# A change to a kernel

A Trainium2 kernel in Tile. Each change is traced through the code before it is run; then its result is given, and at the end why.

## The inputs

From the reference program:

~~~python
D_MODEL = 1024
BATCH = 1
SEQ = 512
DEPTH = 2
CHUNK = 64
D_RWKV = D_MODEL // 2
HEAD_SIZE = 64
N_HEADS = D_RWKV // HEAD_SIZE
D_DECAY_LORA = max(32, int(round(1.8 * D_MODEL ** 0.5 / 32)) * 32)
D_AAA_LORA = max(32, int(round(1.8 * D_MODEL ** 0.5 / 32)) * 32)
D_MV_LORA = max(32, int(round(0.7 * D_MODEL ** 0.5 / 32)) * 32)
D_GATE_LORA = max(32, int(round(0.6 * D_MODEL ** 0.8 / 32)) * 32)
D_POOL = D_MODEL // 2
POOL_WINDOWS = (2, 4, 8, 16)
N_POOL_GROUPS = len(POOL_WINDOWS)
POOL_GROUP = D_POOL // N_POOL_GROUPS
D_FF = ((8 * D_MODEL // 3 + 255) // 256) * 256
N_SHIFT = 3 * D_RWKV + D_DECAY_LORA + D_AAA_LORA + D_GATE_LORA
N_IN = N_SHIFT + D_POOL + 2 * D_MODEL
N_MOD = 6 * D_MODEL
EPS_RMS = 1e-6
EPS_GN = 64e-5
kernel_name = "hybrid_rwkv7_multipool_adaln_trunk"
_drawn_inputs = setup_inputs
def setup_inputs(seed: int = 0) -> dict:
    key = jax.random.key(seed)
    ks = iter(jax.random.split(key, 32))
    f32 = jnp.float32
    def nrm(shape, s):
        return jax.random.normal(next(ks), shape, f32) * s
    def uni(shape, lo, hi):
        return jax.random.uniform(next(ks), shape, f32, lo, hi)
    L, Lv = DEPTH, DEPTH - 1
    return {
        "x": nrm((BATCH, SEQ, D_MODEL), 1.0),
        "c": nrm((BATCH, D_MODEL), 1.0),
        "ada_w": nrm((L, D_MODEL, N_MOD), 0.5 * D_MODEL ** -0.5),
        "ada_b": nrm((L, N_MOD), 0.1),
        "norm1_g": 1.0 + nrm((L, D_MODEL), 0.1),
        "w_in": nrm((L, D_MODEL, N_IN), D_MODEL ** -0.5),
        "v_down": nrm((Lv, D_MODEL, D_MV_LORA), D_MODEL ** -0.5),
        "mu_shift": uni((L, N_SHIFT), 0.0, 1.0),
        "mu_v": uni((Lv, D_MV_LORA), 0.0, 1.0),
        "w0": uni((L, D_RWKV), -6.0, -1.0),
        "w_up": nrm((L, D_DECAY_LORA, D_RWKV), 0.5 * D_DECAY_LORA ** -0.5),
        "a0": nrm((L, D_RWKV), 0.1),
        "a_up": nrm((L, D_AAA_LORA, D_RWKV), 0.5 * D_AAA_LORA ** -0.5),
        "v0": nrm((Lv, D_RWKV), 0.1),
        "v_up": nrm((Lv, D_MV_LORA, D_RWKV), 0.5 * D_MV_LORA ** -0.5),
        "g_up": nrm((L, D_GATE_LORA, D_RWKV), D_GATE_LORA ** -0.5),
        "k_k": 0.85 + nrm((L, D_RWKV), 0.05),
        "k_a": 1.0 + nrm((L, D_RWKV), 0.05),
        "r_k": nrm((L, N_HEADS, HEAD_SIZE), 0.1),
        "lnx_g": 1.0 + nrm((L, D_RWKV), 0.1),
        "lnx_b": nrm((L, D_RWKV), 0.02),
        "pool_w": nrm((L, N_POOL_GROUPS, POOL_GROUP, POOL_GROUP), POOL_GROUP ** -0.5),
        "pool_scale": 1.0 + nrm((L, D_POOL), 0.1),
        "proj_a": nrm((L, D_RWKV, D_MODEL), D_RWKV ** -0.5),
        "proj_b": nrm((L, D_POOL, D_MODEL), D_POOL ** -0.5),
        "w_out": nrm((L, D_MODEL, D_MODEL), D_MODEL ** -0.5),
        "norm2_g": 1.0 + nrm((L, D_MODEL), 0.1),
        "w_gu": nrm((L, D_MODEL, 2 * D_FF), D_MODEL ** -0.5),
        "w_down": nrm((L, D_FF, D_MODEL), D_FF ** -0.5),
        "final_g": 1.0 + nrm((D_MODEL,), 0.1),
    }
def setup_inputs(seed=0):
    import zlib
    import numpy as np
    out = dict(_drawn_inputs(seed))
    spreads = {}
    factors = {'v_down': 2.925,
     'mu_v': 6.544,
     'w_up': 8.0,
     'a0': 8.0,
     'v0': 8.0,
     'v_up': 2.981,
     'k_k': 5.308,
     'k_a': 5.143,
     'lnx_g': 4.264,
     'lnx_b': 8.0}
    for name, (base, spread) in spreads.items():
        noise = np.random.default_rng([zlib.crc32(name.encode()), seed]).standard_normal(out[name].shape)
        drawn = base * np.exp(spread * noise) if base else spread * noise
        out[name] = __import__('jax').numpy.asarray(drawn.astype(out[name].dtype))
    for name, factor in factors.items():
        out[name] = (out[name] * factor).astype(out[name].dtype)
    return out
~~~

## The kernel

This version passes the check below. Parts that the changes do not touch are left out, as marked.

~~~python
import itertools
import math
from contextlib import ExitStack
import numpy as np
import concourse.bacc as bacc
import concourse.bass as bass
import concourse.tile as tile
from concourse import mybir
from concourse.bass_utils import run_bass_kernel_spmd
F32 = mybir.dt.float32
F32R = mybir.dt.float32r
AF = mybir.ActivationFunctionType
ALU = mybir.AluOpType
PSUM = bass.MemoryType.PSUM
DRAM = bass.MemoryType.DRAM
P = 128
D = 1024
S = 512
L = 2
KC = D // P
FF = 2816
FC = FF // P
NJ = 4
C = 64
NC_ = S // C
N_SHIFT = 1824
N_POOL = 512
WINDOWS = (2, 4, 8, 16)
PAD = 16
DECAY = math.exp(-0.5)
EPS_RMS = 1e-6
EPS_GN = 64e-5
O_R, O_K, O_V, O_WL, O_GL = 0, 512, 1024, 1536, 1664
LORA, GL, GV, POOL0, KRV0, GATE0 = 0, 1, 2, 3, 7, 19
N_CH = 35
COLS = {}
def _layout():
    at = 0
    for l in range(L):
        for name, n in (
            ("ada_b", 48), ("norm1_g", 8), ("mu", 15), ("w0", 4), ("a0", 4), ("v0", 4),
            ("k_k", 4), ("k_a", 4), ("r_k", 4), ("lnx_g", 4), ("lnx_b", 4),
            ("pool_scale", 4), ("norm2_g", 8),
        ):
            COLS[name, l] = at
            at += n
    COLS["final_g"] = at
    return at + 8
N_COLS = _layout()
PARS = [(0, slice(0, C), slice(C, P)), (1, slice(C, P), slice(0, C))]
SOME = (1, 1)
NORM = (16, 4)
EARLY = (5, 6, 4, 4)
HEAD = (2, 3, 0)
SLOT = (
    (5, 0, 1), (1, 0, 1), (1, 0, 0), (3, 0, 0), (3, 0, 0),
    (2, 0, 0), (3, 0, 1), (0, 1, 0), (0, 1, 0), (6, 1, 0),
)
SOLVE = (51, 2)
CHAIN = (1, 2, 1, 1)
ALL = slice(0, S)
HALVES = (slice(0, S // 2), slice(S // 2, S))
CST = {"ident": (0, 128), "block": (128, 128), "mask": (256, 128), "reset": (384, 512), "count": (896, 64)}
N_CST = 960
def constants():
    cst = np.zeros((P, N_CST), np.float32)
    p = np.arange(P)
    cst[:, 0:128] = np.eye(P)
    cst[:, 128:256] = (p[:, None] // C) == (p[None, :] // C)
    s, t = (p % C)[:, None], np.arange(C)[None, :]
    cst[:, 256:320] = s < t
    cst[:, 320:384] = s <= t
    cst[:, 384:896] = (np.arange(S) % C != 0)[None, :]
    for g, w in enumerate(WINDOWS):
        cst[:, 896 + 16 * g : 912 + 16 * g] = (1.0 / np.minimum(np.arange(1, 17), w))[None, :]
    return cst
class Trunk:
    def __init__(self, ctx, tc, a, out):
        self.ctx, self.tc, self.nc, self.a, self.out = ctx, tc, tc.nc, a, out
        self.pinned, self.last = False, None
        nc = self.nc
        pool = lambda **k: ctx.enter_context(self.pool(**k))
        self.const = pool(name="const", bufs=1)
        self.wraw = pool(name="wraw", bufs=4)
        self.whl = pool(name="whl", bufs=2)
        self.hp = pool(name="hp", bufs=1)
        self.psum = pool(name="psum", bufs=4, space=PSUM)
        self.dram = pool(name="dram", bufs=1, space=DRAM)
        self.cst = self.const.tile([P, N_CST], F32, name="cst")
        self.cols = self.const.tile([P, N_COLS], F32, name="cols")
        self.ones = self.const.tile([P, P], F32, name="ones")
        self.blockr = self.const.tile([P, P], F32R, name="blockr")
        self.mean = self.const.tile([P, 1], F32, name="mean")
        self.eps = self.const.tile([P, 2], F32, name="eps")
        self.mods = [self.const.tile([P, 48], F32, name=f"mods{l}") for l in range(L)]
        self.gsc = [self.const.tile([P, 16], F32, name=f"gsc{l}") for l in range(L)]
        self.omm = [self.const.tile([P, 15], F32, name=f"omm{l}") for l in range(L)]
        self.omka = [self.const.tile([P, 4], F32, name=f"omka{l}") for l in range(L)]
        self.xs = [self.dram.tile([P, S], F32, name=f"xs{k}") for k in range(KC)]
        self.vf = [self.dram.tile([P, S], F32, name=f"vf{j}") for j in range(NJ)]
    def pool(self, **k):
        if "space" in k:
            return self.tc.tile_pool(**k)
        return self.tc.tile_pool(reuse_waits="tile", **k)
    def c(self, name):
        at, n = CST[name]
        return self.cst[:, at : at + n]
    def col(self, key, i, rows=slice(0, P)):
        at = COLS[key] + i
        return self.cols[rows, at : at + 1]
    def acc(self):
        return self.psum.tile([P, S], F32, tag="acc", name="acc")
    def m(self):
        return self.psum.tile([P, S], F32, tag="m", name="m")
    def weights(self, src, engine=None, pool=None):
        nc = self.nc
        raw = self.wraw.tile([P, 1024], F32, tag="raw", name="raw")
        nc.sync.dma_start(raw, src)
        hi = (pool or self.whl).tile([P, 1024], F32R, tag="whi", name="whi")
        lo = (pool or self.whl).tile([P, 1024], F32R, tag="wlo", name="wlo")
        nc.scalar.copy(hi, raw)
        (engine or nc.vector).tensor_tensor(lo, raw, hi.bitcast(F32), ALU.subtract)
        return hi, lo
    def weights_in(self, l, i, engine=None, pool=None):
        if i != GV:
            return self.weights(self.a["w_in"][l, i], engine, pool)
        nc = self.nc
        raw = self.wraw.tile([P, 1024], F32, tag="raw", name="raw")
        nc.sync.dma_start(raw, self.a["w_in"][l, i])
        both = (pool or self.whl).tile([P, 1024], F32R, tag="whi", name="whi")
        cut = lambda t, at: t.rearrange("p (k n) -> p k n", n=P)[:, :, at : at + C]
        nc.scalar.copy(cut(both, 0), cut(raw, 0))
        (engine or nc.vector).tensor_tensor(cut(both, C), cut(raw, C), cut(both, 0).bitcast(F32), ALU.subtract)
        return both, None
    def mm(self, *args, transpose=False, **k):
        tensor = self.nc.tensor
        i = (tensor.transpose if transpose else tensor.matmul)(*args, **k).ins
        if self.pinned and self.last:
            order = mybir.DependencyInfo(mybir.DependencyClass.NoSync, mybir.DependencyReason.DATA)
            self.tc.add_manual_dep(i, self.last.name, order, reason="order")
        self.last = i
    def block(self, ps, w, i, hi, lo, start, stop):
        if w[1] is None:
            passes = [(ps, P, hi), (ps[0:C], C, lo)]
            for n, (o, m, x) in enumerate(passes if start else passes[::-1]):
                self.mm(o, w[0][:, i * P : i * P + m], x, start=start and n == 0, stop=stop and n == 1)
            return
        wh, wl = w[0][:, i * P : (i + 1) * P], w[1][:, i * P : (i + 1) * P]
        self.mm(ps, wh, hi, start=start, stop=False)
        self.mm(ps, wh, lo, start=False, stop=False)
        self.mm(ps, wl, hi, start=False, stop=stop)
    def split(self, hi, lo, x, engine=None):
        nc = self.nc
        nc.scalar.copy(hi, x)
        (engine or nc.vector).tensor_tensor(lo, x, hi.bitcast(F32), ALU.subtract)
    def rows(self, l, i, pool=None):
        raw = (pool or self.wraw).tile([P, 1024], F32, tag="raw", name="raw")
        self.nc.sync.dma_start(raw, self.a["ada"][l, i])
        return raw
    def modulation(self, l, which, raws=None):
        nc = self.nc
        b = COLS["ada_b", l]
        for i in which:
            raw = raws[i] if raws else self.rows(l, i)
            nc.vector.tensor_tensor_reduce(
                out=raw, in0=raw, in1=self.cact, scale=1.0, scalar=self.cols[:, b + i : b + i + 1],
                op0=ALU.mult, op1=ALU.add, accum_out=self.mods[l][:, i : i + 1],
            )
    def some(self, n):
        for _ in range(n):
            if self.todo:
                l, i = self.todo.pop(0)
                self.modulation(l, [i])
    def gains(self, l, which, lo=0, hi=KC):
        nc = self.nc
        g = COLS[("norm1_g", "norm2_g")[which], l]
        at = 24 * which + 8
        nc.vector.scalar_tensor_tensor(
            out=self.gsc[l][:, 8 * which + lo : 8 * which + hi], in0=self.mods[l][:, at + lo : at + hi],
            scalar=1.0, in1=self.cols[:, g + lo : g + hi], op0=ALU.add, op1=ALU.mult,
        )
    def start(self):
        nc, a = self.nc, self.a
        self.cact = self.const.tile([P, D], F32, name="cact")
        nc.sync.dma_start(self.cact, a["c"].partition_broadcast(P))
        nc.sync.dma_start(self.cols, a["cols"])
        nc.sync.dma_start(self.cst, a["cst"])
        nc.gpsimd.memset(self.ones, 1.0)
        nc.scalar.copy(self.blockr, self.c("block"))
        nc.gpsimd.memset(self.mean, 1.0 / D)
        nc.gpsimd.memset(self.eps[:, 0:1], EPS_RMS)
        nc.gpsimd.memset(self.eps[:, 1:2], EPS_GN)
        nc.scalar.activation(self.cact, self.cact, AF.Silu)
        self.sqrt_soon()
        for l in range(L):
            k = COLS["k_a", l]
            m = COLS["mu", l]
            nc.gpsimd.tensor_scalar(
                self.omm[l], self.cols[:, m : m + 15], -1.0, 1.0, ALU.mult, ALU.add
            )
            nc.gpsimd.tensor_scalar(
                self.omka[l], self.cols[:, k : k + 4], -1.0, 1.0, ALU.mult, ALU.add
            )
    def sqrt_soon(self):
        t = self.const.tile([P, 2], F32, tag="soon", name="soon")
        self.tc.keep_in_program_order(self.nc.scalar.activation(t, self.eps, AF.Sqrt))
    def square(self, x, k, hs):
        nc = self.nc
        if k == 0:
            self.ssum = self.tmp.tile([P, S], F32, tag="ssum", name="ssum", bufs=1)
            nc.scalar.activation(self.ssum[:, hs], x[:, hs], AF.Square)
        else:
            sq = self.tmp.tile([P, S], F32, tag="sq", name="sq", bufs=2)
            nc.scalar.activation(sq[:, hs], x[:, hs], AF.Square)
            nc.vector.tensor_tensor(self.ssum[:, hs], self.ssum[:, hs], sq[:, hs], ALU.add)
    def rstd(self, hs, between=lambda: None):
        nc = self.nc
        n = (hs.stop - hs.start) // P
        st = self.m()
        for w in range(n):
            at = hs.start + w * P
            self.mm(st[:, w : w + 1], self.ssum[:, at : at + P], self.mean, start=True, stop=True)
        r = self.tmp.tile([P, 4], F32, tag="r4", name="r4", bufs=2)
        nc.scalar.activation(r[:, 0:n], st[:, 0:n], AF.Sqrt, bias=self.eps[:, 0:1])
        nc.vector.reciprocal(r[:, 0:n], r[:, 0:n])
        dg = self.tmp.tile([P, S], F32, tag="sq", name="dg", bufs=2)
# ... lines 227 to 231 left out
        rb = st[:, 0 : n * P]
        self.mm(rb, self.ones, dg[:, 0 : n * P], start=True, stop=True)
        return rb
    def new_h(self):
        self.h = [
            (
                self.hp.tile([P, S], F32R, tag=f"hh{k}", name="hh"),
                self.hp.tile([P, S], F32R, tag=f"hl{k}", name="hl"),
            )
            for k in range(KC)
        ]
    def modulated(self, l, which, x, rb, k, hs):
        nc = self.nc
        n = hs.stop - hs.start
        t = self.tmp.tile([P, S], F32, tag="nt", name="nt", bufs=2)[:, 0:n]
        nc.vector.tensor_tensor(t, x[:, hs], rb, ALU.mult)
        h = self.tmp.tile([P, S], F32, tag="nh", name="nh", bufs=2)[:, 0:n]
        sh = self.mods[l][:, 24 * which + k : 24 * which + k + 1]
        g = self.gsc[l][:, 8 * which + k : 8 * which + k + 1]
        self.behind = nc.vector.tensor_scalar(h, t, g, sh, ALU.mult, ALU.add)
        hi, lo = self.h[k]
        nc.scalar.copy(hi[:, hs], h)
        (nc.gpsimd if k % 2 else nc.vector).tensor_tensor(lo[:, hs], h, hi[:, hs].bitcast(F32), ALU.subtract)
    def residual(self, m, ps, l, which, x, hs):
        nc = self.nc
        at = 16 + 24 * which + m
        nc.vector.scalar_tensor_tensor(
            out=x[:, hs], in0=ps[:, hs], scalar=self.mods[l][:, at : at + 1], in1=x[:, hs],
            op0=ALU.mult, op1=ALU.add,
        )
        self.square(x, m, hs)
    def stream(self, items, bank=None):
        ws = [self.weights(*items[0][0])] if items else []
        for i, (_, done) in enumerate(items):
            if i + 1 < len(items):
                ws.append(self.weights(*items[i + 1][0]))
            ps = (bank or self.acc)()
            for k in range(KC):
                self.block(ps, ws[i], k, *self.h[k], k == 0, k == KC - 1)
                if k == KC - 1:
                    done(ps)
                yield
    def go(self, stream, n=None):
        while n is None or n > 0:
            if next(stream, self) is self:
                return
            n = n and n - 1
    def outer(self, banks, ws, hs):
        for k in range(KC):
            hi, lo = self.h[k]
            for ps, w in zip(banks, ws):
                self.block(ps[:, hs], w, k, hi[:, hs], lo[:, hs], k == 0, k == KC - 1)
                yield
    def banked(self, ws):
        return [self.acc() if i < 4 else self.m() for i in range(len(ws))]
    def onward(self, l, which, xs, soon, late, last):
        self.new_h()
        a, b = HALVES
        self.go(last(a))
        ws, banks = soon(), None
        self.pinned = True
        under = last(b)
        for hs in HALVES:
            self.go(under, NORM[0])
# ... lines 296 to 298 left out
            self.go(under)
            if banks is None:
                ws += late()
                banks = self.banked(ws)
            under = self.outer(banks, ws, hs)
        self.go(under)
        self.pinned = False
        return banks
    def shifted(self, l, ps, mu, dst):
        nc = self.nc
        if mu == GV:
            z = self.pt("z")[0:C]
            dst = dst[0:C]
            nc.scalar.copy(z, ps[C:])
            nc.vector.tensor_tensor(z, z, ps[0:C], ALU.add)
            n, x = C, z
        else:
            n, x = P, ps
        nc.scalar.activation(dst, x, AF.Copy, scale=self.omm[l][0:n, mu : mu + 1])
        nc.vector.scalar_tensor_tensor(
            out=dst[:, 1:], in0=x[:, 0 : S - 1], scalar=self.col(("mu", l), mu, slice(0, n)), in1=dst[:, 1:],
            op0=ALU.mult, op1=ALU.add,
        )
    def loras(self, l, sm, sl):
        nc = self.nc
        sub = lambda out, x, hi: nc.vector.tensor_tensor(out, x, hi.bitcast(F32), ALU.subtract)
        raw = [self.wraw.tile([P, 1024], F32, tag="raw", name="raw") for _ in range(3)]
        nc.sync.dma_start(raw[0], self.a["wa_up"][l])
        nc.sync.dma_start(raw[1][0:96, :], self.a["gv_up"][l])
        nc.sync.dma_start(raw[2][:, 0:512], self.a["g_up"][l])
        self.wa = [sl.tile([P, n], F32R, name=f"wa{n}") for n in (1024, 512)]
        nc.scalar.copy(self.wa[0], raw[0])
        for par, h, o in PARS:
            cs = slice(par * 512, (par + 1) * 512)
            sub(self.wa[1][h], raw[0][h, cs], self.wa[0][h, cs])
        self.wgv = [p.tile([96, 512], F32R, name="wgv") for p in (sm, sl)[: l + 1]]
        for i in range(l + 1):
            cs = slice(512 * i, 512 * i + 512)
            nc.scalar.copy(self.wgv[i], raw[1][0:96, cs])
            sub(self.wgv[i][64:96], raw[1][64:96, cs], self.wgv[i][64:96])
        self.wg = [sm.tile([P, 512], F32R, name=f"wg{i}") for i in range(2)]
        self.split(*self.wg, raw[2][:, 0:512])
        self.xwa = [sl.tile([P, S], F32R, name=f"xwa{i}") for i in range(2)]
        self.xgv = [p.tile([96, S], F32R, name="xgv") for p in (sm, sl)[: l + 1]]
        self.xg = [sm.tile([P, S], F32R, name=f"xg{i}") for i in range(2)]
# ... lines 344 to 361 left out
    def gate(self, j, pool):
        nc = self.nc
        js = slice(j * P, (j + 1) * P)
        ps = self.m()
        self.mm(ps, self.wgv[0][:, js], self.xgv[0], start=True, stop=False)
        for w, x in ((0, 0), (0, 1), (1, 0)):
            self.mm(ps, self.wg[w][:, js], self.xg[x], start=False, stop=(w == 1))
        g = pool.tile([P, S], F32, tag="o", name="g", bufs=2)
        nc.scalar.copy(g, ps)
        nc.sync.dma_start(self.g[:, j, :], g)
    def up(self, i, js):
        nc = self.nc
        ps = self.m()
        h = PARS[i][1]
        self.mm(
            ps, self.wa[0][:, 512 * i + js.start : 512 * i + js.stop], self.xwa[i], start=True, stop=False
        )
        self.mm(ps, self.wa[1][h, js], self.xwa[i][h], start=False, stop=True)
        return ps
    def pt(self, name):
        return self.pre.tile([P, S], F32, tag="p", name=name)
    def pooled(self, l, zs, st, fill):
        nc, tc = self.nc, self.tc
        with self.pool(name="pl", bufs=1, side="right") as pl:
            pw = pl.tile([P, 512], F32, name="pw")
            nc.sync.dma_start(pw, self.a["pool_w"][l])
            yb = []
            for g in range(4):
                ps = zs[g]
                self.some(SOME[0])
                z = pl.tile([P, PAD + S], F32, tag="z", name="z", bufs=2)
                nc.gpsimd.memset(z[:, 0:PAD], 0.0)
                nc.scalar.copy(z[:, PAD:], ps)
                s, n = z, 1
                for i in range(g + 1):
                    q = pl.tile([P, PAD + S], F32, tag="q", name="q", bufs=2)
                    o = 2 * n - 1
                    eng = nc.gpsimd if i % 2 == 0 else nc.vector
                    eng.tensor_tensor(q[:, o:], s[:, o:], s[:, o - n : PAD + S - n], ALU.add)
                    s, n = q, 2 * n
                pd = pl.tile([P, S], F32, tag="pd", name="pd", bufs=2)
                nc.vector.scalar_tensor_tensor(
                    out=pd, in0=s[:, PAD:], scalar=1.0 / n, in1=z[:, PAD:], op0=ALU.mult, op1=ALU.subtract
                )
                hd = pl.tile([P, 16], F32, tag="hd", name="hd", bufs=2)
                nc.vector.tensor_tensor(
                    hd, s[:, PAD : PAD + 16], self.c("count")[:, 16 * g : 16 * g + 16], ALU.mult
                )
                nc.vector.tensor_tensor(pd[:, 0:16], hd, z[:, PAD : PAD + 16], ALU.subtract)
                self.go(st, KC)
                self.go(fill, EARLY[g])
                self.gate(g, pl)
                py = self.m()
                self.mm(py, pw[:, g * P : (g + 1) * P], pd, start=True, stop=True)
                sc = self.col(("pool_scale", l), g)
                hi = pl.tile([P, S], F32R, tag=f"yh{g}", name="yh")
                lo = pl.tile([P, S], F32R, tag=f"yl{g}", name="yl")
                nc.scalar.activation(hi, py, AF.Copy, scale=sc)
                nc.vector.scalar_tensor_tensor(
                    out=lo, in0=py, scalar=sc, in1=hi.bitcast(F32), op0=ALU.mult, op1=ALU.subtract
                )
                yb.append((hi, lo))
            self.pb = []
            for m in range(KC):
                if m % 2 == 0:
                    w = self.weights(self.a["proj_b"][l, m // 2])
                ps = self.acc()
                for k in range(4):
                    self.block(ps, w, 4 * (m % 2) + k, *yb[k], k == 0, k == 3)
                o = pl.tile([P, S], F32, tag="o", name="o", bufs=2)
                nc.scalar.copy(o, ps)
                d = self.dram.tile([P, S], F32, tag=f"pb{m}", name="pb")
                nc.sync.dma_start(d, o)
                self.pb.append(d)
                self.some(SOME[1])
    def sums(self, x):
        hi = self.pre.tile([P, S], F32R, tag="p", name="hi")
        self.nc.scalar.copy(hi, x)
        lo = self.pre.tile([P, S], F32R, tag="p", name="lo")
        self.nc.vector.tensor_tensor(lo, x, hi.bitcast(F32), ALU.subtract)
        ps = self.m()
        self.mm(ps, self.blockr, hi, start=True, stop=False)
        self.mm(ps, self.blockr, lo, start=False, stop=True)
        return ps
    def prepare(self, l, j):
        nc, pre = self.nc, self.pre
# ... lines 448 to 459 left out
        nc.scalar.activation(n, k, AF.Square, scale=self.col(("k_k", l), j))
# ... lines 461 to 476 left out
        pp = pre.tile([P, NC_, C + 1], F32, tag="p", name="pp")
# ... lines 478 to 480 left out
        nc.scalar.activation(pi, lc, AF.Exp, scale=DECAY)
# ... lines 482 to 490 left out
        bk = pre.tile([P, NC_, 2, C], F32, tag="bk", name="bk", bufs=2)
# ... lines 492 to 547 left out
    def solve(self):
        nc, tc = self.nc, self.tc
        B = 32
        units = [(j, c) for j in range(NJ) for c in range(NC_)]
        with self.pool(name="sv", bufs=1, side="right") as sv:
            tmp = sv.tile([P, B, B], F32, name="tmp")
            A = sv.tile([P, B, B], F32, name="A")
            T = sv.tile([P, B, B], F32, name="T")
            tn = sv.tile([P, B, B], F32, name="tn")
# ... lines 557 to 569 left out
            for s in range(B - 1):
# ... lines 571 to 577 left out
                nc.vector.tensor_tensor(
                    T[:, s + 1 :, 0 : s + 1], T[:, s + 1 :, 0 : s + 1], tmp[:, 0:n, 0 : s + 1], ALU.subtract
                )
            yield
# ... lines 582 to 590 left out
            for g in range(2):
                ps = self.m()
                for i in range(16):
                    j, c = units[16 * g + i]
                    for par, (r0, r1) in enumerate(below):
                        self.mm(
                            ps[r1, i * B : (i + 1) * B], self.ar[r0, j, par, c, B : 2 * B],
                            tn[r0, 16 * g + i, :], start=True, stop=True, tile_position=(r0.start, r1.start),
                        )
                for r0, r1 in below:
                    nc.scalar.copy(y1[r1, us(g), :], ps[r1].rearrange("p (u t) -> p u t", t=B))
                yield
            for g in range(2):
                ps = self.m()
                for i in range(16):
                    x = 16 * g + i
                    for r0, r1 in below:
                        self.mm(
                            ps[r0, i * B : (i + 1) * B], y1[r1, x, :], self.tt[r1, x, B : 2 * B],
                            start=True, stop=True, tile_position=(r1.start, r0.start),
                        )
                for r0, r1 in below:
# ... lines 613 to 620 left out
    def chain(self, l, sc):
# ... lines 622 to 627 left out
        for c in range(NC_):
            z = self.m()
            for j, par, h, o in units:
                rows = slice(0, P) if c else o
                self.mm(
                    z[h, js(j)], self.ar[rows, j, par, c, 0:C], self.vt[rows, j, c, par, :],
                    start=True, stop=True, tile_position=(rows.start, h.start),
                )
            zs = sc.tile([P, NJ * C], F32, tag="zs", name="zs", bufs=1)
# ... lines 637 to 640 left out
            for j, par, h, o in units:
                self.mm(u[h, js(j)], self.tt[h, j * NC_ + c, :], zs[h, js(j)], start=True, stop=True)
            for par, h, o in PARS:
                copy = nc.scalar.copy if par else nc.vector.tensor_copy
                copy(self.vt[h, :, c, par, :], heads(u)[h])
            next(read, None)
            yield 1
            hn = None
            if c < NC_ - 1:
                hp = self.m()
                for j, par, h, o in units:
                    self.mm(
                        hp[h, js(j)], self.bt[:, j, par, c, :], self.vt[:, j, c, par, :], start=True, stop=True
                    )
                hn = sc.tile([P, NJ, C], F32, tag="hn", name="hn", bufs=2)
                pc = self.pc[:, :, c : c + 1]
                if c:
                    nc.vector.tensor_tensor(hn, heads(hp), hk, ALU.add)
                else:
                    nc.vector.tensor_copy(hn, heads(hp))
                for par, h, o in PARS:
                    nc.vector.tensor_tensor(
                        self.vt[h, :, c + 1, par, :], hn[h], pc[h].to_broadcast([C, NJ, C]), ALU.mult
                    )
                nc.gpsimd.tensor_tensor(hn, hn, pc.to_broadcast([P, NJ, C]), ALU.mult)
            if c % 2 == 0:
                y2 = self.acc().rearrange("p (c n) -> p c n", c=2)
            y = y2[:, c % 2, :]
            if c:
                for j, par, h, o in units:
                    self.mm(y[h, js(j)], self.kr[h, j, c, C:P], hk[h, j, :], start=(j == 0), stop=False)
            for j, par, h, o in units:
                self.mm(
                    y[h, js(j)], self.ar[:, j, par, c, C:P], self.vt[:, j, c, par, :],
                    start=(not c and j == 0), stop=(j == NJ - 1),
                )
            next(read, None)
# ... lines 678 to 685 left out
    def read(self, l, sc, c, y):
        nc = self.nc
        ts = slice(c * C, (c + 2) * C)
        b = sc.tile([P, NJ, 2 * C], F32, tag="b", name="b", bufs=2)
        nc.sync.dma_start(b, self.bv[:, :, ts])
        g = sc.tile([P, NJ, 2 * C], F32, tag="g", name="g", bufs=2)
        nc.sync.dma_start(g, self.g[:, :, ts])
        n = 2 * NJ
        st = sc.tile([P, n, 6], F32, tag="st", name="st", bufs=2)
        mv = sc.tile([P, n, 2], F32, tag="mv", name="mv", bufs=2)
# ... lines 696 to 703 left out
        yn = sc.tile([P, n, C], F32, tag="yn", name="yn", bufs=1)
        yield
        yt = self.acc().rearrange("p (j t) -> p j t", t=2 * C)
        for k in range(2):
            for i in range(NJ * k, NJ * k + NJ):
                nc.vector.tensor_scalar(
                    yn[:, i, :], y8[:, i, :], mv[:, i, 0:1], mv[:, i, 1:2], ALU.subtract, ALU.mult
                )
            yield
        for k in range(2):
            for i in range(2):
                at = NJ * k + 2 * i
                self.mm(
                    yt[:, 2 * i : 2 * i + 2, k * C : (k + 1) * C],
                    yn[:, at : at + 2, :].rearrange("p j t -> p (j t)"), self.c("ident"), transpose=True,
                )
        for j in range(NJ):
            nc.vector.scalar_tensor_tensor(
                out=b[:, j, :], in0=yt[:, j, :], scalar=self.col(("lnx_g", l), j), in1=b[:, j, :],
                op0=ALU.mult, op1=ALU.add,
            )
        nc.gpsimd.tensor_tensor(b, b, g, ALU.mult)
        hi, lo = self.ya[0][:, :, ts], self.ya[1][:, :, ts]
        nc.scalar.copy(hi, b)
        nc.vector.tensor_tensor(lo, b, hi.bitcast(F32), ALU.subtract)
    def mixer(self, l):
        nc, tc = self.nc, self.tc
        right = ExitStack()
        low = ExitStack()
        self.pre = right.enter_context(self.pool(name="pre", bufs=13, side="right"))
        sl = right.enter_context(self.pool(name="sl", bufs=1, side="right"))
        sm = low.enter_context(self.pool(name="sm", bufs=1, side="right"))
        zs = [self.early.pop(g) for g in range(POOL0, KRV0) if g in self.early]
        rest = range(POOL0 + len(zs), KRV0)
        st = self.stream([((self.a["w_in"][l, g],), zs.append) for g in rest], self.m)
        self.go(st, KC)
        self.loras(l, sm, sl)
        self.g = self.dram.tile([P, NJ, S], F32, tag="g", name="gd")
        self.krv = {}
        def krv(j, i):
            def done(ps):
                if i == 0:
                    self.krv[j] = []
                t = self.pt("krv"[i])
                self.shifted(l, ps, 3 + 3 * j + i, t)
                self.krv[j].append(t)
            return (self.a["w_in"][l, KRV0 + 3 * j + i],), done
        fill = self.stream([krv(j, i) for j in range(NJ) for i in range(3)])
        prep = [self.prepare(l, j) for j in range(NJ)]
        self.pooled(l, zs, st, fill)
        st = fill
        low.close()
        gate = {}
        with ExitStack() as ctx:
            ga = ctx.enter_context(self.pool(name="ga", bufs=2))
            def gated(i, m):
                def done(ps):
                    g = ga.tile([P, S], F32, tag="g", name="g")
                    nc.scalar.activation(g, ps, AF.Sigmoid)
                    d = self.dram.tile([P, S], F32, tag=f"g{i}{m}", name="gd")
                    nc.sync.dma_start(d, g)
                    gate[i, m] = d
                return (self.a["w_in"][l, GATE0 + 8 * i + m], nc.gpsimd), done
            gates = self.stream([gated(i, m) for i in range(2) for m in range(KC)])
            rw = ctx.enter_context(self.pool(name="rw", bufs=1))
            self.kr = rw.tile([P, NJ, NC_, P], F32, name="kr")
            self.ar = rw.tile([P, NJ, 2, NC_, P], F32, name="ar")
            self.bt = rw.tile([P, NJ, 2, NC_, C], F32, name="bt")
            self.vt = rw.tile([P, NJ, NC_, 2, C], F32, name="vt")
            self.pc = rw.tile([P, NJ, NC_], F32, name="pc")
            self.bv = self.dram.tile([P, NJ, S], F32, tag="bv", name="bvd")
            for n in HEAD:
                self.go(st, n)
                next(prep[0])
            self.go(st, 3 * KC - sum(HEAD) - sum(EARLY))
            for j in range(NJ):
                last = j == NJ - 1
                for n, ahead, some in SLOT:
                    self.go(gates if last else st, (n + 1) // 2 if last else n)
                    if some:
                        self.some(1)
                    if not ahead:
                        next(prep[j], None)
                    elif not last:
                        next(prep[j + 1])
            right.close()
            gp = ctx.enter_context(self.pool(name="gp", bufs=1))
            self.tt = gp.tile([P, NJ * NC_, C], F32, name="tt")
            solve = self.solve()
            next(solve)
            self.go(gates, SOLVE[0])
            self.pinned = True
            for _ in solve:
                self.go(gates, SOLVE[1])
            yap = right.enter_context(self.pool(name="ya", bufs=1, side="right"))
            self.ya = [yap.tile([P, NJ, S], F32R, name=n) for n in ("yah", "yal")]
            with self.pool(name="ch", bufs=1) as sc:
                for step in self.chain(l, sc):
                    self.go(gates, CHAIN[step])
            self.pinned = False
            self.go(gates)
        ya = [(self.ya[0][:, j, :], self.ya[1][:, j, :]) for j in range(NJ)]
        self.xp = self.left.enter_context(self.pool(name="xp", bufs=1))
        self.tmp = self.left.enter_context(self.pool(name="t2", bufs=1))
        self.some(len(self.todo) - 8)
        if l == 0:
            self.gains(l, 1)
        with ExitStack() as ctx:
            mx = ctx.enter_context(self.pool(name="mx", bufs=1))
            mixed = []
            with self.pool(name="mg", bufs=3) as mg:
                for m in range(KC):
                    if m % 2 == 0:
                        w = self.weights(self.a["proj_a"][l, m // 2])
                    ps = self.acc()
                    for k in range(4):
                        self.block(ps, w, 4 * (m % 2) + k, *ya[k], k == 0, k == 3)
                    g0, g1, pb = (mg.tile([P, S], F32, tag=n, name=n) for n in ("g0", "g1", "pb"))
                    nc.sync.dma_start(g0, gate[0, m])
                    nc.sync.dma_start(g1, gate[1, m])
                    nc.sync.dma_start(pb, self.pb[m])
                    nc.gpsimd.tensor_tensor(g1, g1, pb, ALU.mult)
                    nc.vector.tensor_tensor(g0, ps, g0, ALU.mult)
                    nc.vector.tensor_tensor(g0, g0, g1, ALU.add)
                    hi = mx.tile([P, S], F32R, name=f"mh{m}")
                    lo = mx.tile([P, S], F32R, name=f"ml{m}")
                    self.split(hi, lo, g0)
                    mixed.append((hi, lo))
            right.close()
            self.sqrt_soon()
            wo = ctx.enter_context(self.pool(name="wo", bufs=3))
            wk = ctx.enter_context(self.pool(name="wk", bufs=4))
            def product(m, w, hs):
                ps = self.acc() if hs.start == 0 else self.m()
                for k in range(KC):
                    hi, lo = mixed[k]
                    self.block(ps[:, hs], w, k, hi[:, hs], lo[:, hs], k == 0, k == KC - 1)
                    if k == KC - 1:
                        self.residual(m, ps, l, 0, self.x[m], hs)
                    yield
            for m in range(KC):
                x = self.xp.tile([P, S], F32, tag=f"x{m}", name="x")
                nc.sync.dma_start(x, self.a["x"][m] if l == 0 else self.xs[m])
                self.x.append(x)
            wout = lambda m, pool=None: self.weights(self.a["w_out"][l, m], None, pool)
            for m in range(5):
                self.go(product(m, wout(m), ALL))
            w = [wout(m, wo) for m in range(5, KC)]
            self.banks = self.onward(
                l, 1, self.x,
                lambda: [self.weights(self.a["w_gu"][l, i], nc.gpsimd if i % 2 else None, wk) for i in range(4)],
                lambda: [],
                lambda hs: itertools.chain(*(product(5 + i, w[i], hs) for i in range(3))),
            )
    def mlp(self, l):
        nc, tc = self.nc, self.tc
        right, left = ExitStack(), ExitStack()
        mr = right.enter_context(self.pool(name="mr", bufs=1, side="right"))
        ml = left.enter_context(self.pool(name="ml", bufs=1))
        hid = []
        for m in range(FC):
            ps = []
            for i in range(2 * m, 2 * m + 2):
                if i < len(self.banks):
                    ps.append(self.banks[i])
                else:
                    w = self.weights(self.a["w_gu"][l, i], nc.gpsimd if i % 2 == 1 else None)
                    ps.append(self.acc())
                    for k in range(KC):
                        self.block(ps[-1], w, k, *self.h[k], k == 0, k == KC - 1)
                    with tc.issue_after(self.behind.ins):
                        self.some(1)
            s = mr.tile([P, S], F32, tag="s", name="s", bufs=2)
            nc.scalar.activation(s, ps[0], AF.Silu)
            nc.vector.tensor_tensor(s, s, ps[1], ALU.mult)
            pool = ml if m < 8 else mr
            hi = pool.tile([P, S], F32R, name=f"fh{m}")
            lo = pool.tile([P, S], F32R, name=f"fl{m}")
            self.split(hi, lo, s)
            hid.append((hi, lo))
        self.sqrt_soon()
        if l < L - 1:
            self.gains(l + 1, 0)
        t3 = right.enter_context(self.pool(name="t3", bufs=1, side="right"))
        ws = {}
        def product(m, hs):
            ps = self.acc() if hs.start == 0 else self.m()
            for k in range(FC):
                n = m * FC + k
                if n // 8 not in ws:
                    ws[n // 8] = self.weights(
                        self.a["w_down"][l, n // 8], None, t3 if n // 8 == FC - 1 else None
                    )
                hi, lo = hid[k]
                self.block(ps[:, hs], ws[n // 8], n % 8, hi[:, hs], lo[:, hs], k == 0, k == FC - 1)
                if k == FC - 1:
                    self.residual(m, ps, l, 1, self.x[m], hs)
                    if l < L - 1:
                        nc.sync.dma_start(self.xs[m][:, hs], self.x[m][:, hs])
                yield
# ... lines 904 to 906 left out
        if l < L - 1:
            self.gains(l + 1, 1)
            def weights(i, pool=None):
                return self.weights_in(l + 1, i, nc.gpsimd if i % 2 else None, pool)
            def late():
                right.close()
                left.close()
                wk = self.left.enter_context(self.pool(name="wk", bufs=2))
                return [weights(i, wk) for i in range(2, 4)]
            banks = self.onward(l + 1, 0, self.x, lambda: [weights(i) for i in range(2)], late, lambda hs: product(KC - 1, hs))
            self.early = dict(enumerate(banks))
        else:
            self.go(product(KC - 1, HALVES[0]))
            under = product(KC - 1, HALVES[1])
            self.pinned = True
            for hs in HALVES:
                self.go(under, NORM[0])
# ... lines 924 to 931 left out
                self.go(under)
            right.close()
            left.close()
    def run(self):
        nc, tc = self.nc, self.tc
        with self.pool(name="t1", bufs=1) as self.tmp, self.pool(name="w0", bufs=7) as w0:
            xin = []
            for k in range(KC):
                x = w0.tile([P, S], F32, name=f"xi{k}", bufs=1)
                nc.sync.dma_start(x, self.a["x"][k])
                xin.append(x)
            self.start()
            for k in range(KC):
                self.square(xin[k], k, ALL)
            ws, raws = [], {}
            for k in range(KC):
                raws[KC + k] = self.rows(0, KC + k, w0)
                raws[k] = self.rows(0, k, w0)
                if k < KRV0:
                    ws.append(self.weights_in(0, k, nc.gpsimd, w0))
            self.new_h()
            rb = self.rstd(ALL)
            for k in range(KC):
                self.modulation(0, (KC + k, k), raws)
                self.gains(0, 0, k, k + 1)
                self.modulated(0, 0, xin[k], rb, k, ALL)
            banks = self.banked(ws)
            self.go(self.outer(banks, ws, ALL))
            self.early = dict(enumerate(banks))
        self.todo = [(0, i) for i in range(16, 48)]
        for l in range(L):
            self.x = []
            with ExitStack() as self.left:
                self.mixer(l)
                if l < L - 1:
                    self.todo += [(l + 1, i) for i in range(48)]
                self.mlp(l)
def lay_out(i):
    f = np.float32
    con = np.ascontiguousarray
    i = {k: np.asarray(v) for k, v in i.items()}
    a = {"c": con(i["c"][0]), "cst": constants()}
    a["x"] = con(i["x"][0].T.reshape(KC, P, S))
    a["ada"] = con(i["ada_w"].transpose(0, 2, 1).reshape(L, 48, P, D))
    def blocks(w, kc):
        l, k, n = w.shape
        w = w.reshape(l, kc, P, n // P, P).transpose(0, 3, 2, 1, 4)
        return w
# ... lines 980 to 985 left out
    for g in range(4):
        idx.append((POOL0 + g, np.arange(N_SHIFT + g * P, N_SHIFT + (g + 1) * P)))
    for j in range(NJ):
        for n, o in enumerate((O_K, O_R, O_V)):
            idx.append((KRV0 + 3 * j + n, np.arange(o + j * P, o + (j + 1) * P)))
    for g in range(16):
        at = N_SHIFT + N_POOL + g * P
        idx.append((GATE0 + g, np.arange(at, at + P)))
    for ch, cols in idx:
        win[:, :, ch * P : ch * P + len(cols)] = i["w_in"][:, :, cols]
# ... lines 996 to 1021 left out
    def put(key, v):
        v = v.reshape(-1, P).T
        cols[:, COLS[key] : COLS[key] + v.shape[1]] = v
# ... lines 1025 to 1033 left out
def build(nc, arrays):
    aps = {
        n: nc.dram_tensor(f"in_{n}", v.shape, F32, kind="ExternalInput").ap() for n, v in arrays.items()
    }
    out = nc.dram_tensor("out_y", (KC, P, S), F32, kind="ExternalOutput").ap()
    with tile.TileContext(nc) as tc, ExitStack() as ctx:
        Trunk(ctx, tc, aps, out).run()
def kernel(**inputs):
    nc = bacc.Bacc("TRN2", target_bir_lowering=False, num_devices=1)
    arrays = lay_out(inputs)
    build(nc, arrays)
    r = run_bass_kernel_spmd(nc, [{f"in_{n}": v for n, v in arrays.items()}], core_ids=[0])
    y = r.results[0]["out_y"]
    return np.ascontiguousarray(y.reshape(D, S).T).reshape(1, S, D)
~~~

## The check

Each version is built for the chip and then run in the instruction-level simulator with its race detector on. The run must end, and the outputs must be finite and agree with the reference within bounds. A version can fail by a data race, a semaphore race, a deadlock, NaN or inf, wrong values, a read of memory that it has not written, or a refusal by the build. The simulator fills memory that was never written with NaN and refuses most reads of bytes that still belong to an earlier tile. Tile gives a tile its slot at its first write; tiles of one tag take their slots in the order in which the code first writes them, while other ready work may be reordered; a deadlock over slots is found when the kernel is built. The race detector takes semaphore waits and drains, with what follows from them, as order. Queue order serves between TensorE's matmuls and transposes, except in the row-tile case below; on another engine it does not order a compute instruction's write after an earlier compute instruction's read, whatever the distance. It also counts as data races, when nothing orders them, two engines on one PSUM bank and 32-partition quadrant, reads included; two matmuls from different row tiles of one tiling mode into one bank and quadrant; and two Pool instructions in which different Q7 cores both read or both write the same 16 partitions, the cores being counted from each operand's start partition. A wait on an engine's compute instruction covers its earlier compute instructions. Most reads of SBUF or PSUM bytes last written under another tensor's name are refused, padding included.

## Change 1, to the kernel above

~~~diff
--- before.py
+++ after.py
@@ -77,11 +77,12 @@
 class Trunk:
     def __init__(self, ctx, tc, a, out):
         self.ctx, self.tc, self.nc, self.a, self.out = ctx, tc, tc.nc, a, out
-        self.pinned, self.last = False, None
+        self.pinned, self.last, self.by_dma = False, None, False
+        self.third, self.turn = None, 0
         nc = self.nc
         pool = lambda **k: ctx.enter_context(self.pool(**k))
         self.const = pool(name="const", bufs=1)
-        self.wraw = pool(name="wraw", bufs=4)
+        self.wraw = pool(name="wraw", bufs=2)
         self.whl = pool(name="whl", bufs=2)
         self.hp = pool(name="hp", bufs=1)
         self.psum = pool(name="psum", bufs=4, space=PSUM)
@@ -116,10 +117,19 @@
         nc = self.nc
         raw = self.wraw.tile([P, 1024], F32, tag="raw", name="raw")
         nc.sync.dma_start(raw, src)
-        hi = (pool or self.whl).tile([P, 1024], F32R, tag="whi", name="whi")
-        lo = (pool or self.whl).tile([P, 1024], F32R, tag="wlo", name="wlo")
+        if pool is None:
+            pool = self.whl
+            if self.third is not None:
+                self.turn = (self.turn + 1) % 3
+                pool = self.whl if self.turn else self.third
+        hi = pool.tile([P, 1024], F32R, tag="whi", name="whi")
+        lo = pool.tile([P, 1024], F32R, tag="wlo", name="wlo")
         nc.scalar.copy(hi, raw)
-        (engine or nc.vector).tensor_tensor(lo, raw, hi.bitcast(F32), ALU.subtract)
+        if self.by_dma:
+            nc.scalar.activation(lo, raw, AF.Copy, scale=-1.0)
+            nc.gpsimd.dma_start(lo.bitcast(F32), src, accum_op=ALU.add)
+        else:
+            nc.vector.tensor_tensor(lo, raw, hi.bitcast(F32), ALU.subtract)
         return hi, lo
     def weights_in(self, l, i, engine=None, pool=None):
         if i != GV:
@@ -261,10 +271,10 @@
         )
         self.square(x, m, hs)
     def stream(self, items, bank=None):
-        ws = [self.weights(*items[0][0])] if items else []
+        ws = [self.weights(*x[0]) for x in items[:2]]
         for i, (_, done) in enumerate(items):
-            if i + 1 < len(items):
-                ws.append(self.weights(*items[i + 1][0]))
+            if i + 2 < len(items):
+                ws.append(self.weights(*items[i + 2][0]))
             ps = (bank or self.acc)()
             for k in range(KC):
                 self.block(ps, ws[i], k, *self.h[k], k == 0, k == KC - 1)
@@ -730,6 +740,9 @@
         nc, tc = self.nc, self.tc
         right = ExitStack()
         low = ExitStack()
+        self.by_dma = True
+        deep = ExitStack()
+        self.third = deep.enter_context(self.pool(name="third", bufs=1, side="right"))
         self.pre = right.enter_context(self.pool(name="pre", bufs=13, side="right"))
         sl = right.enter_context(self.pool(name="sl", bufs=1, side="right"))
         sm = low.enter_context(self.pool(name="sm", bufs=1, side="right"))
@@ -830,7 +843,9 @@
                     self.split(hi, lo, g0)
                     mixed.append((hi, lo))
             right.close()
+            deep.close()
             self.sqrt_soon()
+            self.by_dma, self.third = False, None
             wo = ctx.enter_context(self.pool(name="wo", bufs=3))
             wk = ctx.enter_context(self.pool(name="wk", bufs=4))
             def product(m, w, hs):
~~~

### Trace

1. The hunks, in order.
- `__init__`: new state `by_dma`, `third`, `turn`; `wraw` goes from 4 slots to 2.
- `weights`: with no pool given, tiles rotate between `whl` (2 slots each of `whi`, `wlo`) and `third` (1 slot each). `lo` is made either by a DVE subtract or by a negated ACT copy plus an accumulating DMA issued from Pool. `engine` is no longer used here.
- `stream`: weights are fetched two items ahead instead of one.
- `mixer`, first hunk: `by_dma` is set and the pool `third` is opened on the right side, under `pre`.
- `mixer`, second hunk: `deep.close()`, then both states are reset.

2. `wraw` with 2 slots: does `loras` stick? It makes three `raw` tiles and DMAs into `raw[0]`, `raw[1]`, `raw[2]` before the copies. The third DMA must have a slot back. `raw[0]` is read by `nc.scalar.copy(self.wa[0], raw[0])` and by the two `sub` calls, none of which needs `raw[2]`. They are ready work for other engines, so they can run while the DMA waits. Part of `loras` is left out, but the three DMAs and the readers of `raw[0]` are printed. No cycle appears here.

3. The new `lo`: is it right in value? `hi` is `raw` rounded to F32R. The ACT copy with `scale=-1.0` rounds `-raw` to the same grid, so `lo` is `-hi` if rounding is symmetric. The DMA then adds `src` in fp32, giving `raw - hi`. The destination is `lo.bitcast(F32)` and the source is F32, so the DMA casts nothing. The Trainium skill's DMA page ties accumulate to the GpSimd queue, and this DMA is on `nc.gpsimd`. Source and destination are each `[P, 1024]`, with every element named once. The order ACT write, DMA read-modify-write, matmul read runs through one tile, so Tile's dependency tracking orders it. Whether a builder check objects to an F32 writer of F32R matmul data is not shown by the printed lines.

4. Dropped `engine`: the subtract now always runs on DVE when `by_dma` is false. Its operands are SBUF tiles, legal there. Only speed changes.

5. Pool nesting. `third` is opened before `pre`, `sl` and `sm` on the right side; `right.close()` precedes `deep.close()`. `yap` is opened later in `right`, above `third`, and closes before it. The nesting is last-in first-out. The total space cannot be formed from the printed lines; `third` adds 8 KiB per partition while `wraw` gives back 8 KiB.

6. Prefetch by two: how many weight tiles are live where another user of `weights` comes in between? Take layer 0. `run` passes `w0` for its weights, so `turn` is 0 when `mixer` begins. `banks` has 7 entries, so `early` holds 0 to 6, `zs` gets four banks and `rest` is empty; the first `stream` issues nothing.
 `fill` has 12 items, f0 to f11. Inside `pooled`, `self.go(fill, EARLY[g])` advances it by 5, 6, 4, 4, which is 19 steps.
 - First advance: f0 (`turn` 1, `whl`), f1 (`turn` 2, `whl`), then at i=0 f2 (`turn` 0, `third`).
 - Step 9 enters i=1 and issues f3 (`turn` 1, `whl`, taking a slot after f0's last matmul at step 8).
 - Step 17 enters i=2 and issues f4 (`turn` 2, `whl`, after f1 at step 16).
 - Step 19 stops in f2 after k=2.
 At that point f2 sits in `third`, and f3 and f4 fill both slots of `whl`.

7. Now the `proj_b` loop of `pooled`: `w = self.weights(self.a["proj_b"][l, m // 2])` at m = 0, 2, 4, 6. These take pb0 (`turn` 0, `third`), pb1 (`turn` 1, `whl`), pb2 (`turn` 2, `whl`), pb3 (`third`).
 pb0 needs f2's slot. f2's matmuls k=3..7 come later in the code, in `self.go(st, n)` of `mixer`, but their `acc` bank was already written, so they are ready work and can be moved ahead. `pinned` is False here, so `mm` adds no order edge. pb0 then gets its slot, and m=0 and m=1 can run.

8. pb1 needs a `whl` slot. Both are held by f3 and f4. Can f3's matmuls be moved ahead as f2's were? Their output is `ps = (bank or self.acc)()`, a new tile of tag `acc`, first written at item i=3. In the code that is after the whole of `pooled`, hence after the `acc` tiles of m = 0..7. Tiles of one tag take slots in the order the code first writes them, so f3's `acc` has to follow the `acc` tiles of m = 2..7. The one for m=2 is first written by a matmul reading pb1.
 The circle is: pb1's `hi` waits for the release of f3 or f4; f3's release waits for its matmuls; those wait for their `acc` turn; that turn waits for m=2, whose matmul waits for pb1. f4 is one item further back, on a later `acc`, so it cannot break the circle.

9. Does the older depth close this suspicion? With one item ahead, after 19 steps only f2 and f3 are live in the two `whl` slots. f2's remainder frees one, pb0 takes it, and pb1 to pb3 reuse that slot in turn while f3 keeps the other. One slot circulated. Now the one that circulates is `third`, while pb1 is sent to `whl`, where nothing is released. The count agrees with the earlier code passing and the changed code sticking.

10. Could the rotation send pb1 elsewhere? No printed call between uses `weights` without a pool: `some` goes through `rows`, and `gate` uses none. If an unseen line shifted the rotation, the result would be alike. With f3 in `third`, pb1 asks `third`; with f4 in `third`, pb1 reuses pb0's `whl` slot but pb2 asks `third`, held by f4. Every phase ends in the same kind of circle.

11. Weighing: the circle of step 8 arises in layer 0 on every schedule that keeps the slot order, and is found when the kernel is built. A builder objection to the F32 view (step 3) is only a possibility. The forecast is a deadlock over the slots of `whi`/`wlo` and `acc`.

Verdict before the run: it deadlocks (chance of passing: 5 in 100).

### Result

The version deadlocked.

~~~text
DeadlockException: Deadlock detected!
Tile whi_838 (needed by I-840, InstTensorCopy from kernel.py::127) is waiting for a slot of tag 'whi' (without tag= or offset=, a tile's tag is its name) of pool 'whl' (bufs=2); all of that tag's slots are held by whi_661, whi_760.
Tile wlo_839 (needed by I-841, InstActivation from kernel.py::129) is waiting for a slot of tag 'wlo' (without tag= or offset=, a tile's tag is its name) of pool 'whl' (bufs=2); all of that tag's slots are held by wlo_662, wlo_761.
Tile raw_907 (needed by I-908, InstDMACopy from kernel.py::168) is waiting for a slot of tag 'raw' (without tag= or offset=, a tile's tag is its name) of pool 'wraw' (bufs=2); all of that tag's slots are held by raw_836, raw_883.
If the tiles on a line above must be live at the same time, raise bufs= for their tag or give some of them another tag.
  line 1059, in kernel: build(nc, arrays)
  line 1054, in build: with tile.TileContext(nc) as tc, ExitStack() as ctx:
~~~

## Why change 1 failed

Another version passed the same check. Against the failing version (the hunks that bear on the fault; 2 others are left out):

~~~diff
--- before.py
+++ after.py
@@ -78,11 +78,11 @@
     def __init__(self, ctx, tc, a, out):
         self.ctx, self.tc, self.nc, self.a, self.out = ctx, tc, tc.nc, a, out
         self.pinned, self.last, self.by_dma = False, None, False
-        self.third, self.turn = None, 0
+        self.third, self.turn, self.ahead = None, 0, 1
         nc = self.nc
         pool = lambda **k: ctx.enter_context(self.pool(**k))
         self.const = pool(name="const", bufs=1)
-        self.wraw = pool(name="wraw", bufs=2)
+        self.wraw = pool(name="wraw", bufs=3)
         self.whl = pool(name="whl", bufs=2)
         self.hp = pool(name="hp", bufs=1)
         self.psum = pool(name="psum", bufs=4, space=PSUM)
@@ -271,10 +271,10 @@
         )
         self.square(x, m, hs)
     def stream(self, items, bank=None):
-        ws = [self.weights(*x[0]) for x in items[:2]]
+        ws = []
         for i, (_, done) in enumerate(items):
-            if i + 2 < len(items):
-                ws.append(self.weights(*items[i + 2][0]))
+            while len(ws) < min(len(items), i + 1 + self.ahead):
+                ws.append(self.weights(*items[len(ws)][0]))
             ps = (bank or self.acc)()
             for k in range(KC):
                 self.block(ps, ws[i], k, *self.h[k], k == 0, k == KC - 1)
@@ -765,6 +764,7 @@
         prep = [self.prepare(l, j) for j in range(NJ)]
         self.pooled(l, zs, st, fill)
         st = fill
+        self.ahead, self.by_dma = 2, True
         low.close()
         gate = {}
         with ExitStack() as ctx:
@@ -845,7 +845,7 @@
             right.close()
             deep.close()
             self.sqrt_soon()
-            self.by_dma, self.third = False, None
+            self.by_dma, self.third, self.ahead = False, None, 1
             wo = ctx.enter_context(self.pool(name="wo", bufs=3))
             wk = ctx.enter_context(self.pool(name="wk", bufs=4))
             def product(m, w, hs):
~~~

The change lets `stream` fetch two items ahead. After `self.go(fill, EARLY[g])` has run 5+6+4+4 = 19 steps, `fill` has issued five weights: item 2 in `third`, items 3 and 4 in the two `whl` slots. The message's holders whi_661 and whi_760 are these two: counting instruction ids on from whi_760 puts the first `proj_b` `raw` at 789, the second at 836, the third at 883.

Item 2's bank is already written, so its matmuls can move ahead and free `third` for the first `proj_b` weight. The second, whi_838, needs `whl`. Item 3 frees its slot only through matmuls into a new `acc`, which in code order follows the `acc` tiles of m=2 to 7; m=2 reads whi_838. That closes the circle. raw_907 is a consequence: raw_836 and raw_883 belong to weights whose `hi` has no slot.

The deciding rule, that tiles of one tag are first written in code order, is Tile's; the message names the slots, not `acc`.

`self.ahead` stays 1 until `self.pooled` returns, so only item 3 waits there with a slot that cannot circulate. That cures it. `wraw` at 3 alone would leave the circle (not run). In the passing kernel, one-ahead fetching protected these lines.

On a chip. The build stops while the instructions are being ordered, so no program exists and nothing reaches a chip.

The trace in hindsight. Step 8 decided it, resting on the count of step 6: items 3 and 4 in `whl`, the second `proj_b` weight sent there. The instruction ids confirm both, and that the first `proj_b` weight did get `third`, as step 7 said. The `raw` line of the message, not foreseen, follows from the same circle. Step 2 rested partly on left-out lines of `loras`; the message names no tile of it. Step 3's doubt about an F32 view of F32R matmul data stays open: the build stopped over slots, and no hunk printed here touches that line. The passing version still sets `self.by_dma`, which suggests that the check accepts a route through the accumulating DMA there.

To carry over. When a prefetch grows deeper in a generator that is suspended while other code takes weights from the same rotating slots, count the tiles its unfinished items hold at the suspension, and check whether their readers can run before the later code's tiles of the output tag.
